# A change to a kernel

A Trainium2 kernel in Tile. Each change is traced through the code before it is run; then its result is given, and at the end why.

## The inputs

From the reference program:

~~~python
D_MODEL = 2048
BATCH = 1
SEQ = 256
DEPTH = 1
DEC_BATCH = 1
DEC_SEQ = 1024
PAST_LEN = 128
N_MEM = 256
D_MIX = D_MODEL
EPS = 1e-6
SSD_WIDTH = D_MIX // 2
SSD_HEAD_DIM = 64
SSD_HEADS = SSD_WIDTH // SSD_HEAD_DIM
SSD_GROUPS = 2
SSD_STATE = 128
SSD_CHUNK = 128
D_CONV = 5
CONV_CH = SSD_WIDTH + 2 * SSD_GROUPS * SSD_STATE
DT_MIN = 1e-3
DT_MAX = 1e-1
ATT_WIDTH = D_MIX // 4
ATT_HEAD_DIM = 64
ATT_HEADS = ATT_WIDTH // ATT_HEAD_DIM
ATT_KV_HEADS = 2
WINDOW = 128
BLOCK = 128
MEM_WIDTH = D_MIX - SSD_WIDTH - ATT_WIDTH
MEM_HEADS = 4
MEM_HEAD_DIM = MEM_WIDTH // MEM_HEADS
IN_SIZES = (CONV_CH, SSD_WIDTH, 2 * SSD_HEADS,
            ATT_HEADS * ATT_HEAD_DIM, ATT_KV_HEADS * ATT_HEAD_DIM, ATT_KV_HEADS * ATT_HEAD_DIM, ATT_WIDTH,
            MEM_WIDTH, MEM_WIDTH)
D_IN = sum(IN_SIZES)
kernel_name = 'hymba_bidir_ssd_swa_mem_encoder'
_drawn_inputs = setup_inputs
def setup_inputs(seed: int = 0) -> dict:
    key = jax.random.key(seed)
    ks = jax.random.split(key, 24)
    f32 = jnp.float32
    def nrm(k, shape, scale):
        return jax.random.normal(k, shape, f32) * scale
    u = jax.random.uniform(ks[8], (DEPTH, 2, SSD_HEADS), f32)
    dt0 = jnp.exp(u * (math.log(DT_MAX) - math.log(DT_MIN)) + math.log(DT_MIN))
    return {
        'x_prompt': nrm(ks[0], (BATCH, SEQ, D_MODEL), 1.0),
        'x_sample': nrm(ks[1], (DEC_BATCH, DEC_SEQ, D_MODEL), 1.0),
        'mem_prompt': nrm(ks[2], (BATCH, N_MEM, D_MODEL), 1.0),
        'mem_sample': nrm(ks[3], (DEC_BATCH, N_MEM, D_MODEL), 1.0),
        'norm_g': 1.0 + nrm(ks[4], (DEPTH, D_MODEL), 0.02),
        'w_in': nrm(ks[5], (DEPTH, D_MODEL, D_IN), D_MODEL ** -0.5),
        'conv_w': nrm(ks[6], (DEPTH, D_CONV, CONV_CH), D_CONV ** -0.5),
        'conv_b': nrm(ks[7], (DEPTH, CONV_CH), 0.02),
        'dt_bias': dt0 + jnp.log(-jnp.expm1(-dt0)),
        'a_log': jnp.log(jax.random.uniform(ks[9], (DEPTH, 2, SSD_HEADS), f32, minval=1.0, maxval=16.0)),
        'd_skip': 1.0 + nrm(ks[10], (DEPTH, SSD_HEADS), 0.02),
        'ssd_norm_g': 1.0 + nrm(ks[11], (DEPTH, SSD_WIDTH), 0.02),
        'q_norm_g': 1.0 + nrm(ks[12], (DEPTH, ATT_HEAD_DIM), 0.02),
        'k_norm_g': 1.0 + nrm(ks[13], (DEPTH, ATT_HEAD_DIM), 0.02),
        'sink': nrm(ks[14], (DEPTH, ATT_HEADS), 0.5),
        'mem_norm_g': 1.0 + nrm(ks[15], (DEPTH, D_MODEL), 0.02),
        'w_mem_kv': nrm(ks[16], (DEPTH, D_MODEL, 2 * MEM_WIDTH), D_MODEL ** -0.5),
        'mq_norm_g': 1.0 + nrm(ks[17], (DEPTH, MEM_HEAD_DIM), 0.02),
        'mk_norm_g': 1.0 + nrm(ks[18], (DEPTH, MEM_HEAD_DIM), 0.02),
        'w_out': nrm(ks[19], (DEPTH, D_MIX, D_MODEL), D_MIX ** -0.5),
    }
def setup_inputs(seed=0):
    import zlib
    import numpy as np
    out = dict(_drawn_inputs(seed))
    spreads = {}
    factors = {'norm_g': 3.399,
     'conv_b': 2.924,
     'd_skip': 8.0,
     'ssd_norm_g': 4.785,
     'q_norm_g': 8.0,
     'k_norm_g': 8.0,
     'sink': 8.0,
     'mem_norm_g': 8.0,
     'mq_norm_g': 8.0,
     'mk_norm_g': 8.0}
    for name, (base, spread) in spreads.items():
        noise = np.random.default_rng([zlib.crc32(name.encode()), seed]).standard_normal(out[name].shape)
        drawn = base * np.exp(spread * noise) if base else spread * noise
        out[name] = __import__('jax').numpy.asarray(drawn.astype(out[name].dtype))
    for name, factor in factors.items():
        out[name] = (out[name] * factor).astype(out[name].dtype)
    return out
~~~

## The kernel

This version passes the check below. Parts that the changes do not touch are left out, as marked.

~~~python
import math
from collections import deque
from contextlib import ExitStack
import concourse.bass as bass
import concourse.tile as tile
from concourse import mybir
from concourse.masks import make_identity
from concourse._compat import with_exitstack
F32 = mybir.dt.float32
F32R = mybir.dt.float32r
BF16 = mybir.dt.bfloat16
I32 = mybir.dt.int32
U32 = mybir.dt.uint32
AF = mybir.ActivationFunctionType
ALU = mybir.AluOpType
AX = mybir.AxisListType
P = 128
D = 2048
KT = D // P
NT = 10
NS = 8
EPS = 1e-6
HP = (30, 100, 100)
# ... lines 24 to 30 stand in the diff
FAR = 1e30
UNITS = (0, 8, 1, 9, 2, 10, 3, 11, 4, 12, 5, 13, 6, 7)
PAIRS = ('za0', 'za1', 'zm0', 'zm1', 'y0', 'y1', 'm0', 'm1', 'x0', 'x1', 'x2', 'x3', 'x4', 'x5')
C_X, C_Z, C_DT, C_Q, C_K, C_V, C_ZA, C_MQ, C_ZM = 0, 1536, 2560, 2592, 3104, 3232, 3360, 3872, 4384
R_G, R_MG, R_SG, R_CB, R_CW, R_N = 0, 16, 32, 40, 52, 112
@with_exitstack
def hymba_encoder_kernel(
    ctx: ExitStack,
    tc: tile.TileContext,
    x_prompt, x_sample, mem_prompt, mem_sample, dt_bias, a_log, d_skip, q_norm_g, k_norm_g, sink,
    mq_norm_g, mk_norm_g, x_turned, mem_turned, w_in_laid, w_in_pairs, w_mem_laid, w_out_laid, w_out_pairs, vecs,
    y_first, y_turned,
):
    nc = tc.nc
    V, A, G, T, S = nc.vector, nc.scalar, nc.gpsimd, nc.tensor, nc.sync
    x_prompt, x_sample, mem_prompt, mem_sample = x_prompt[0], x_sample[0], mem_prompt[0], mem_sample[0]
    def xrow(t):
# ... lines 48 to 51 left out
    xp = ctx.enter_context(tc.tile_pool(name="xp", bufs=1))
    wp = ctx.enter_context(tc.tile_pool(name="wp", bufs=3))
    rp = ctx.enter_context(tc.tile_pool(name="rp", bufs=2))
    ev = ctx.enter_context(tc.tile_pool(name="ev", bufs=2))
    sm = ctx.enter_context(tc.tile_pool(name="sm", bufs=2))
    early, beside = ExitStack(), ExitStack()
    fin = early.enter_context(tc.tile_pool(name="early", bufs=1))
    acc = ctx.enter_context(tc.tile_pool(name="acc", bufs=5, space=bass.MemoryType.PSUM))
    mix = ctx.enter_context(tc.tile_pool(name="mix", bufs=3, space=bass.MemoryType.PSUM))
    dr = ctx.enter_context(tc.tile_pool(name="dr", bufs=1, space=bass.MemoryType.DRAM))
    def const(shape, name, dtype=F32):
        return cp.tile(shape, dtype, tag=name, name=name)
    def lconst(shape, name, dtype=F32):
        return cl.tile(shape, dtype, tag=name, name=name)
    def psum(name):
        return mix.tile([P, 512], F32, tag="mix", name=name)
    identr = const([P, P], "identr", F32R)
    ident = identr.bitcast(F32)
    one = const([P, 1], "one")
    V.memset(one, 1.0)
    ones = one.broadcast_to([P, P])
    mhalf = const([P, 16], "mhalf")
    V.memset(mhalf, -0.5)
    whole = rp.tile([P, 640], F32, tag="ch", name="whole", bufs=CH)[:, :P]
# ... lines 76 to 82 stand in the diff
    xbc_d = dram([12, P, NT * P], "xbc_d")
    z_d = [[dram([P, 512], f"z{c}_{t}") for t in range(NT)] for c in range(2)]
    zT_d = [[dram([P, 4, 640], f"zT{c}_{g}") for g in range(2)] for c in range(2)]
    yT_d = dram([P, 4, 640], "yT")
    q_d = [dram([P, 512], f"q_{t}") for t in range(NT)]
    mq_d = [dram([P, 512], f"mq_{t}") for t in range(NT)]
    mT_d = dram([P, 4, 640], "mT")
# ... lines 90 to 95 stand in the diff
    mr_d = [dram([P, 512], f"mr_{i}") for i in range(4)]
    mv_d = dram([P, 4, 512], "mv_d")
    def rsqrt(dst, src, scale, n):
        G.tensor_scalar(out=dst, in0=src, scalar1=scale, scalar2=EPS, op0=ALU.mult, op1=ALU.add)
        G.tensor_tensor(out=dst, in0=dst, in1=mhalf[:, :n], op=ALU.pow)
    def hv(ap, n=8):
        return ap.rearrange("p (h d) -> p h d", h=n)
    def hb(ap, n, d):
        return ap.unsqueeze(2).broadcast_to([P, n, d])
    lanes = (deque(), deque())
    turn = [0]
    done = set()
    def queue(lane, fn, ts):
        for t in ts:
            lanes[lane].append(((fn.__name__, t), fn(t)))
    marks = []
    def step(lane):
        name, gen = lane[0]
        try:
            with ExitStack() as st:
                for ins in marks:
                    st.enter_context(tc.issue_after(ins))
                next(gen)
        except StopIteration:
            lane.popleft()
            done.add(name)
    owed = [0.0, 0.0]
    def pump(rates):
        for i in range(2):
            owed[i] = owed[i] + rates[i] if lanes[i] else 0.0
        while max(owed) >= 1:
            i = turn[0] ^ 1
            i = turn[0] = i if owed[i] >= 1 else i ^ 1
            owed[i] -= 1
            if lanes[i]:
                step(lanes[i])
    def need(fn, ts):
# ... lines 133 to 138 stand in the diff
    def new_quad(q):
        cur["H", q] = xp.tile([P, 4, 640], F32R, tag=f"xH{q}", name=f"xH{q}")
        cur["L", q] = xp.tile([P, 4, 640], F32R, tag=f"xL{q}", name=f"xL{q}")
    def fill_direct(q, j, src, gain=None, n=640, norm=False):
        ch = rp.tile([P, 640], F32, tag="ch", name="chd", bufs=CH)[:, :n]
        last_load[0] = S.dma_start(ch, src)
        yield
        if j == 0:
# ... lines 147 to 153 stand in the diff
            V.tensor_sub(l, ch, h.bitcast(F32))
        else:
            A.activation(h, ch, AF.Copy, scale=gain)
            V.scalar_tensor_tensor(out=l, in0=ch, scalar=gain, in1=h.bitcast(F32), op0=ALU.mult, op1=ALU.subtract)
        yield
    def wsplit(raw, h, l):
        a = A.activation(h, raw, AF.Copy)
        b = V.tensor_sub(l, raw, h.bitcast(F32))
        marks[:] = a.ins, b.ins
    def w_laid(src, n):
        def load(k, raw):
            S.dma_start(raw, src[k])
        return load, n
    def laid_in(name):
        o, n, tok_ = W_AT[name]
        flat = w_in_laid[o:o + D * n]
        return flat.rearrange("(k p c) -> k p c", p=P, c=n if tok_ else 512)
# ... lines 171 to 178 left out
    def block_tok(w, nt, evac, before_last=None, feats=range(KT), places=range(KT)):
        load, n = w
        ps = [acc.tile([P, 512], F32, tag="acc", name="acc") for _ in range(nt)]
# ... lines 182 to 209 left out
    def block_feat(name, evac):
        ps = [[acc.tile([P, 512], F32, tag="acc", name="acc") for _ in range(2)] for _ in range(2)]
# ... lines 212 to 242 left out
    def ev_gate(c, base):
        def f(i, ps):
            z = ev.tile([P, 512], F32, tag="evt" if i % 2 else "evu", name="zs")
            A.activation(z, ps, AF.Tanh, scale=0.5)
            V.scalar_tensor_tensor(out=z, in0=z, scalar=1.0, in1=ps, op0=ALU.add, op1=ALU.mult)
            S.dma_start(z_d[c][base + i], z)
        return f
    def ev_gateT(c, grp, f0):
        def f(fc, ps):
            z = ev.tile([P, 640], F32, tag="evu", name="zs")
            for b in range(2):
                zb, p = z[:, b * 320:b * 320 + 320], ps[b][:, :320]
                A.activation(zb, p, AF.Tanh, scale=0.5)
                V.scalar_tensor_tensor(out=zb, in0=zb, scalar=1.0, in1=p, op0=ALU.add, op1=ALU.mult)
            S.dma_start(zT_d[c][grp][:, f0 + fc, :], z)
        return f
    def ev_raw(dst, base):
        def f(i, ps):
            z = ev.tile([P, 512], F32, tag="evt" if i % 2 else "evu", name="qs")
            A.activation(z, ps, AF.Copy)
            S.dma_start(dst[base + i], z)
        return f
    def ev_dtkv(base):
        def f(i, ps):
            t = base + i
            r = ev.tile([P, P], F32, tag="evt" if i % 2 else "evu", name="kraw")
            A.activation(r, ps[:, 32:160], AF.Copy)
# ... lines 270 to 274 left out
    def some_left():
        with ExitStack() as st:
            for ins in marks:
                st.enter_context(tc.issue_after(ins))
            left.popleft()()
    def conv_work(grp, fc, u):
        n = 646 if grp else 638
        cw = [vec[:, R_CW + k * 12 + fc:R_CW + k * 12 + fc + 1] for k in range(5)]
        c = []
        def first_tap():
            c.append(ev.tile([P, 650], F32, tag="evt", name="c")[:, :n])
            A.activation(c[0], u[:, :n], AF.Identity, scale=cw[0], bias=vec[:, R_CB + fc:R_CB + fc + 1])
        def tap(k):
            if grp == 0 and k == 2:
                V.tensor_copy(carry[:, fc, :], u[:, 638:642])
            V.scalar_tensor_tensor(out=c[0], in0=u[:, k:k + n], scalar=cw[k], in1=c[0], op0=ALU.mult, op1=ALU.add)
        def silu():
            A.activation(u[:, :n], c[0], AF.Tanh)
        def last():
            V.scalar_tensor_tensor(out=u[:, :n], in0=u[:, :n], scalar=1.0, in1=c[0], op0=ALU.add, op1=ALU.mult)
            if grp == 0:
# ... lines 296 to 307 left out
    def ev_conv(grp, f0):
        us = []
        def f(fc, ps):
# ... lines 311 to 315 left out
            A.activation(u[:, 4:324], ps[0][:, :320], AF.Copy)
            A.activation(u[:, 324:388], ps[1][:, :64], AF.Copy)
            A.activation(u[:, 392:648], ps[1][:, 64:320], AF.Copy)
            us.append(u)
            if len(us) == 2:
                left.extend(conv_two(*[conv_work(grp, f0 + i, us[i]) for i in range(2)]))
        return f
    def ev_out(c0):
        def f(t, ps):
            if t in (0, 3):
                yt = rp.tile([P, 640], F32, tag="ch", name="yt", bufs=CH)[:, :512]
# ... lines 327 to 332 left out
    def w2(name):
        return mp.tile([P, 512], F32, tag="wa", name=name, bufs=WA)
    def ev_mk(i, ps):
        kr = ev.tile([P, 512], F32, tag="evt" if i % 2 else "evu", name="mkr")
        A.activation(kr, ps, AF.Copy)
        S.dma_start(mr_d[i], kr)
    def ev_mv(i, ps):
        o = ev.tile([P, 512], F32, tag="evt" if i % 2 else "evu", name="mvo")
        A.activation(o, ps, AF.Copy)
        S.dma_start(mv_d[:, i, :], o)
    def mk_prep(i):
# ... lines 344 to 350 left out
        A.activation(sq, kr, AF.Square, scale=rm)
        V.reduce_sum(out=ss, in_=hv(sq, 4), axis=AX.X)
# ... lines 353 to 356 left out
        V.scalar_tensor_tensor(out=hv(kr, 4), in0=hv(kr, 4), scalar=rm, in1=hb(r, 4, P), op0=ALU.mult, op1=ALU.mult)
# ... lines 358 to 360 left out
        ps = psum("pmk")
# ... lines 362 to 364 left out
        if i < 2:
            A.activation(mkH[:, :, c], hv(ps, 4), AF.Copy)
            V.tensor_sub(mkL[:, :, c], hv(ps, 4), mkH[:, :, c].bitcast(F32))
        else:
            o = w2("mko")
            A.activation(o, ps, AF.Copy)
            S.dma_start(mk_d[:, :, c], hv(o, 4))
        yield
    def mem_values(b):
# ... lines 374 to 376 left out
        for a in range(2):
            V.tensor_scalar(out=mv[:, a, :], in0=mv[:, a, :], scalar1=rx[:, 10 + 2 * b + a:11 + 2 * b + a],
                            scalar2=None, op0=ALU.mult)
        yield
    def mem_swap(_):
        for b in range(2):
# ... lines 383 to 385 left out
            A.activation(hh, hv(k, 2), AF.Copy)
            V.tensor_sub(mkL[:, 2 * b:2 * b + 2, :], hv(k, 2), hh.bitcast(F32))
        yield
    def k_prep(t):
# ... lines 390 to 395 left out
        V.reduce_sum(out=ss, in_=hv(sq, 2), axis=AX.X)
# ... lines 397 to 402 left out
        kh = mp.tile([P, 4, 2, 64], F32R, tag="wa", name="kh", bufs=WA)
        for d in range(2):
            A.activation(kh[:, 0:2, d, :], r3, AF.Copy)
# ... lines 406 to 409 left out
        ps = psum("pk")
        kf = kh.rearrange("p a b d -> p (a b d)")
        for a in range(4):
            T.transpose(ps[:, a * P:(a + 1) * P].bitcast(F32R), kf[:, a * P:(a + 1) * P], identr)
# ... lines 414 to 416 left out
        A.activation(kL[:, :, c], hv(ps[:, 256:], 2), AF.Copy)
# ... lines 418 to 422 left out
    def dt_prep(t0):
        grp = t0 // 5
# ... lines 425 to 427 left out
        wj, dd = [a[:, t6:t6 + 5, :].rearrange("p t h -> p (t h)") for a in (wj_all, dd_all)]
        t5 = lambda a: a.rearrange("p (t h) -> p t h", t=5)
        x = flat(dt_all)
        e, s = [mp.tile([P, 512], F32, tag="xs", name=n, bufs=2)[:, :160] for n in "es"]
        w, l = [mp.tile([P, 512], F32, tag="ya", name=n, bufs=2)[:, :160] for n in "wl"]
        V.scalar_tensor_tensor(out=e, in0=x, scalar=-1.0, in1=x, op0=ALU.mult, op1=ALU.min)
        A.activation(e, e, AF.Exp)
        V.tensor_scalar(out=s, in0=e, scalar1=2.0, scalar2=None, op0=ALU.add)
        V.reciprocal(out=s, in_=s)
        V.tensor_mul(s, s, e)
        V.tensor_mul(w, s, s)
        V.tensor_scalar(out=e, in0=w, scalar1=1.0 / 17, scalar2=None, op0=ALU.mult)
        for c in (15, 13, 11, 9, 7, 5, 3):
            V.scalar_tensor_tensor(out=e, in0=e, scalar=1.0 / c, in1=w, op0=ALU.add, op1=ALU.mult)
        V.scalar_tensor_tensor(out=e, in0=e, scalar=1.0, in1=s, op0=ALU.add, op1=ALU.mult)
        V.tensor_scalar(out=e, in0=e, scalar1=2.0, scalar2=None, op0=ALU.mult)
        V.scalar_tensor_tensor(out=x, in0=x, scalar=0.0, in1=e, op0=ALU.max, op1=ALU.add)
# ... lines 445 to 448 left out
        V.tensor_scalar(out=w, in0=x, scalar1=1e-30, scalar2=None, op0=ALU.max)
        V.tensor_scalar(out=l, in0=w.bitcast(I32), scalar1=math.log(2.0) / 2 ** 23, scalar2=-126.957 * math.log(2.0),
                        op0=ALU.mult, op1=ALU.add)
# ... lines 452 to 457 left out
        ps = psum("pacs")
# ... lines 459 to 462 left out
        ac = wb("ac", shape=(P, 512))
        A.activation(ac[:, :320], ps[:, :320], AF.Copy)
        for _ in range(2):
            A.activation(s, l, AF.Exp)
# ... lines 467 to 471 left out
            V.scalar_tensor_tensor(out=l, in0=d, scalar=2.0, in1=l, op0=ALU.mult, op1=ALU.add)
        A.activation(flat(eacs_all), ac[:, 0:160], AF.Exp)
        A.activation(flat(cd_all), ac[:, 160:320], AF.Exp)
        V.tensor_sub(wj, l, ac[:, 0:160])
        V.tensor_add(dd, wj, ac[:, 160:320])
        A.activation(dd, dd, AF.Exp)
        yield
        ps = psum("pact")
        T.transpose(ps[:, :P], ac[:, 0:128], ident)
        T.transpose(ps[:32, P:2 * P], ac[:, 128:160], ident)
        acT = wb("acT", shape=(P, 512))
        A.activation(acT[:, :P], ps[:, :P], AF.Copy)
        A.activation(acT[:32, P:2 * P], ps[:32, P:2 * P], AF.Copy)
        S.dma_start(ac_d[grp][0:P, :], acT[:, :P])
        S.dma_start(ac_d[grp][P:160, :], acT[:32, P:2 * P])
        yield
    def attn(t):
        lo, hi = (0, NS) if t < NS else (NS, NT)
# ... lines 490 to 494 left out
        grp, ti = divmod(t, 5)
# ... lines 496 to 502 left out
        V.reduce_sum(out=ss, in_=hv(sq), axis=AX.X)
        r = sm.tile([P, 8], F32, tag="s8", name="qr", bufs=4)
        rsqrt(r, ss, 1.0 / 64, 8)
        G.tensor_tensor(out=r, in0=r, in1=steep, op=ALU.mult)
        for _ in range(3):
# ... lines 508 to 512 left out
        for b in range(2):
            qh = mp.tile([P, 4, 2, 64], F32R, tag="wa", name="qh", bufs=WA)
            qb = q3[:, 4 * b:4 * b + 4, :]
            A.activation(qh[:, :, 0, :], qb, AF.Copy)
            V.tensor_sub(qh[:, :, 1, :], qb, qh[:, :, 0, :].bitcast(F32))
            yield
            ps = psum("pq")
            qf = qh.rearrange("p a b d -> p (a b d)")
            for a in range(4):
                T.transpose(ps[:, a * P:(a + 1) * P].bitcast(F32R), qf[:, a * P:(a + 1) * P], identr)
            o = mp.tile([P, 512], F32R, tag="qT", name="qT", bufs=2)
            A.activation(o, ps, AF.Copy)
            qT.append(o)
        z = w2("za")
        S.dma_start(hv(z, 4), zT_d[0][grp][:, :, tc_])
# ... lines 528 to 530 left out
        def scores(rr):
            lg = mp.tile([P, 2, 385], F32, tag="lg", name="lg", bufs=2)
            G.tensor_copy(lg[:, :, nk:nk + 1], ns8[:, rr, :].unsqueeze(2))
            nm = sm.tile([P, 2], F32, tag="m2", name="nm", bufs=10)
            for kv in range(2):
                h = 4 * kv + rr
                ps = psum("psc")
                st = qT[kv][:, rr * P:(rr + 1) * P]
                T.matmul(ps[:, :nk], st, kT[:, kv, s0 * P:s0 * P + nk], start=True, stop=False)
                T.matmul(ps[:, :nk], st, kL[:, kv, s0 * P:s0 * P + nk], start=False, stop=True)
                V.tensor_tensor_reduce(out=lg[:, kv, :nk], in0=pdist[:, d0:d0 + nk], in1=ps[:, :nk], scale=2.0 ** -(h + 1),
                                       scalar=nsink[:, h:h + 1], op0=ALU.add, op1=ALU.min, accum_out=nm[:, kv:kv + 1])
            den = sm.tile([P, 2], F32, tag="m2", name="den", bufs=10)
            for kv in range(2):
                A.activation(lg[:, kv, :nk + 1], lg[:, kv, :nk + 1], AF.Exp, scale=-1.0, bias=nm[:, kv:kv + 1],
                             accum_out=den[:, kv:kv + 1])
            V.reciprocal(out=den, in_=den)
            for kv in range(2):
                V.tensor_scalar(out=lg[:, kv, :nk], in0=lg[:, kv, :nk], scalar1=den[:, kv:kv + 1], scalar2=0.5,
                                op0=ALU.mult, op1=ALU.mult)
            state_[rr] = lg
        def turn_(rr):
            lg = state_.pop(rr)
            if rr % 2 == 0:
                state_["pT"] = mp.tile([P, 2, 2, 384], F32, tag="pT", name="pT", bufs=1)
            pT = state_["pT"]
            for kv in range(2):
                pt = psum("ppt")
                for a in range(na):
                    T.transpose(pt[:, a * P:(a + 1) * P], lg[:, kv, a * P:(a + 1) * P], ident)
                A.activation(pT[:, kv, rr % 2, :nk], pt[:, :nk], AF.Copy)
        oT = w2("oT")
        def values(half):
            pT = state_.pop("pT")
            po = psum("po")
# ... lines 566 to 593 left out
        S.dma_start(oT_d[0][grp][:, :, tc_], hv(oT, 4))
    def mem_attn(t):
        grp, ti = divmod(t, 5)
        tc_ = slice(ti * P, (ti + 1) * P)
        qr = mp.tile([P, 512], F32R, tag="wa", name="mq", bufs=WA)
        q = qr.bitcast(F32)
        if grp == 0:
# ... lines 601 to 604 left out
        def turned():
            ps = psum("pmq")
            for h in range(4):
                T.transpose(ps[:, h * P:(h + 1) * P].bitcast(F32R), qr[:, h * P:(h + 1) * P], identr)
            return ps
        tok_ = turned() if grp == 0 else q
# ... lines 611 to 613 left out
        V.reduce_sum(out=ss, in_=hv(sq, 4), axis=AX.X)
# ... lines 615 to 617 left out
        feat_ = q if grp == 0 else turned()
        qh = mp.tile([P, 512], F32R, tag="qT", name="mqh", bufs=2)
        A.activation(qh, feat_, AF.Copy)
        ql = mp.tile([P, 512], F32R, tag="qT", name="mql", bufs=2)
        V.tensor_sub(ql, feat_, qh.bitcast(F32))
        z = w2("zm")
        S.dma_start(hv(z, 4), zT_d[1][grp][:, :, tc_])
# ... lines 625 to 627 left out
        def scores(hp):
            ps = psum("pms")
# ... lines 630 to 638 left out
            V.scalar_tensor_tensor(out=m, in0=m, scalar=-1.0, in1=r[:, 2 * hp:2 * hp + 2], op0=ALU.mult, op1=ALU.mult)
            pr = mp.tile([P, 512], F32, tag="lg", name="mpr", bufs=2)
            den = sm.tile([P, 2], F32, tag="m2", name="mden", bufs=10)
            for j in range(2):
                A.activation(pr[:, j * 256:(j + 1) * 256], ps[:, j * 256:(j + 1) * 256], AF.Exp,
                             scale=r[:, 2 * hp + j:2 * hp + j + 1], bias=m[:, j:j + 1], accum_out=den[:, j:j + 1])
            V.reciprocal(out=den, in_=den)
            for j in range(2):
                c = slice(j * 256, (j + 1) * 256)
                V.tensor_scalar(out=pr[:, c], in0=pr[:, c], scalar1=den[:, j:j + 1], scalar2=0.5,
                                op0=ALU.mult, op1=ALU.mult)
            st_[hp] = pr
        def turn_(hp):
            pr = st_[hp]
            pt = psum("pmt")
            for a in range(4):
                T.transpose(pt[:, a * P:(a + 1) * P], pr[:, a * P:(a + 1) * P], ident)
            if hp == 0:
                st_["pT"] = mp.tile([P, 2, 768], F32, tag="pT", name="mpT", bufs=1)
            pT = st_["pT"][:, hp, :512]
            A.activation(pT, pt, AF.Copy)
            st_[hp] = pT
        oT = w2("moT")
        def values(hp):
            pT = st_.pop(hp)
            po = psum("pmo")
# ... lines 665 to 683 left out
        S.dma_start(oT_d[1][grp][:, :, tc_], hv(oT, 4))
        yield
    def wb(name, dtype=F32, shape=(P, 512)):
        return mp.tile(list(shape), dtype, tag="wb", name=name, bufs=WBB)
    def ssd_up(t):
        first = t in (0, NS)
        last = t in (NS - 1, NT - 1)
        tok = slice(t * P, (t + 1) * P)
        bcr = mp.tile([P, 4, P], F32R, tag="bc", name="bc", bufs=1)
# ... lines 693 to 695 left out
        for g in range(2):
            x = wb("xc", F32R, shape=(P, 4, P))
            S.dma_start(x.bitcast(F32), xbc_d[4 * g:4 * g + 4, :, tok].rearrange("f p c -> p f c"))
            xc.append(x)
        for _ in range(6 if t == 0 else 8 if t == 4 else 3):
            yield
        ps = psum("pcb")
        for g in range(2):
            T.matmul(ps[:, g * P:(g + 1) * P], bc[:, g, :], bc[:, 2 + g, :], start=True, stop=True)
            T.transpose(ps[:, 256 + g * P:256 + (g + 1) * P].bitcast(F32R), bcr[:, g, :], identr)
        bth = mp.tile([P, 2, P], F32R, tag="btok", name="bth", bufs=1)
        btl = mp.tile([P, 2, P], F32R, tag="btl", name="btl", bufs=1)
        V.tensor_copy(bth, hv(ps[:, 256:512], 2))
        V.tensor_sub(btl, hv(ps[:, 256:512], 2), bth.bitcast(F32))
        cb = mp.tile([P, 2, P], F32, tag="cb", name="cb", bufs=1)
        A.activation(cb, hv(ps[:, :256], 2), AF.Copy)
        yield
        cd2 = wb("cd2", shape=(P, 2, P))
        V.tensor_mul(cd2, cb, ident.unsqueeze(1).broadcast_to([P, 2, P]))
        cbd = sm.tile([P, 2], F32, tag="s2", name="cbd", bufs=4)
        V.reduce_sum(out=cbd, in_=cd2, axis=AX.X)
        dco = sm.tile([P, 16], F32, tag="dco", name="dco", bufs=2)
        for g in range(2):
            c = slice(8 * g, 8 * g + 8)
            V.scalar_tensor_tensor(out=dco[:, c], in0=dt_all[:, t, 16 + 8 * g:24 + 8 * g], scalar=cbd[:, g:g + 1],
                                   in1=dskip[:, c], op0=ALU.mult, op1=ALU.add)
        mts = {}
        rows_ = {}
        def rows(q):
            rf = mp.tile([P, 512], F32, tag="rf", name="rf", bufs=2)
            mt = mp.tile([P, 512], F32, tag="rb", name="rb", bufs=RBB)
            r0 = 32 * (t % 5) + 4 * q
            for d, r in enumerate((rf, mt)):
                S.dma_start(r, ac_d[t // 5][r0 + 16 * d:r0 + 16 * d + 4, :]
                            .rearrange("h c -> (h c)").partition_broadcast(P))
            rows_[q] = rf, mt
        xsT = []
        for g in range(2):
            ps = psum("pxs")
            for j in range(4):
                T.transpose(ps[:, j * P:(j + 1) * P].bitcast(F32R), xc[g][:, j, :], identr)
            xt = mp.tile([P, 512], F32, tag="xs", name="xs", bufs=2)
            V.tensor_copy(xt, ps)
            xsT.append(xt)
# ... lines 740 to 744 left out
        ya = []
        for g in range(2):
            c = slice(g * 512, (g + 1) * 512)
            a = mp.tile([P, 512], F32, tag="ya", name="ya", bufs=2)
            ya.append(a)
            rows(g)
            if not last:
                xf = wb("xf")
                V.tensor_mul(hv(xf), hv(xsT[g]), hb(dd_all[:, (t + 1) % 6, 8 * g:8 * g + 8], 8, 64))
                fh = wb("fh", F32R)
                A.activation(fh, xf, AF.Copy)
            if not first:
                pf = psum("pyf")
# ... lines 758 to 760 left out
            if not last:
                fl = wb("fl", F32R)
                V.tensor_sub(fl, xf, fh.bitcast(F32))
            if not first:
                xb = wb("xb")
                V.tensor_mul(hv(xb), hv(xsT[g]), hb(dd_all[:, (t + 1) % 6, 16 + 8 * g:24 + 8 * g], 8, 64))
                bh = wb("bh", F32R)
                A.activation(bh, xb, AF.Copy)
            yield
            if not last:
                ps = psum("pst")
# ... lines 772 to 775 left out
                    V.tensor_copy(state[:, c], ps)
                else:
                    V.tensor_mul(hv(state[:, c]), hv(state[:, c]), hb(cd_all[:, t, 8 * g:8 * g + 8], 8, 64))
                    V.tensor_add(state[:, c], state[:, c], ps)
                yield
            if not first:
                bl = wb("bl", F32R)
                V.tensor_sub(bl, xb, bh.bitcast(F32))
                yield
                ps = psum("pst")
                into(ps, g, bh, bl)
                st = wb("st")
                A.activation(st, ps, AF.Copy)
                S.dma_start(sb_d[t][:, c], st)
                yield
        def expo(q):
            for d, r in enumerate(rows_[q]):
# ... lines 793 to 818 stand in the diff
        yield
        yield
        choose(0)
        expo(1)
        rows(2)
# ... lines 824 to 853 stand in the diff
        if "y" in last_y:
            t, ys, rs = last_y.pop("y")
            for g in range(2):
                V.tensor_scalar(out=ys[g], in0=ys[g], scalar1=rs[:, g:g + 1], scalar2=None, op0=ALU.mult)
                last_y[g] = t, ys[g]
    def turn_ssd(g):
        if g in last_y:
            t, y = last_y.pop(g)
            ps = psum("pr")
            for j in range(4):
                T.transpose(ps[:, j * P:(j + 1) * P], y[:, j * P:(j + 1) * P], ident)
            o = mp.tile([P, 512], F32, tag="rb", name="so", bufs=RBB)
            A.activation(o, ps, AF.Copy)
            S.dma_start(oT_d[2 + g][t // 5][:, :, t % 5 * P:(t % 5 + 1) * P], hv(o, 4))
    def ssd_down(t):
        first = t in (0, NS)
        last = t in (NS - 1, NT - 1)
        tok = slice(t * P, (t + 1) * P)
        ss = sm.tile([P, 2], F32, tag="s2", name="yss", bufs=4)
        if not last:
            cc = mp.tile([P, 2, P], F32, tag="btok", name="cc", bufs=1)
            S.dma_start(cc, xbc_d[10:12, :, tok].rearrange("f p c -> p f c"))
        ld = []
        for g in range(2):
            c = slice(g * 512, (g + 1) * 512)
            y = mp.tile([P, 512], F32, tag="ya" if t % 2 else "rf", name="yd", bufs=2)
            S.dma_start(y, yp_d[t][:, c])
            if g == 0 and t < 5:
                z = mp.tile([P, 512], F32R, tag="xs", name="zd", bufs=2)
                S.dma_start(hv(z.bitcast(F32), 4), yT_d[:, :, tok])
            else:
                z = mp.tile([P, 512], F32, tag="xs", name="zd", bufs=2)
                S.dma_start(z, z_d[g][t])
            st = None
# ... lines 888 to 902 stand in the diff
                    T.transpose(z[:, j * P:(j + 1) * P].bitcast(F32R), zr[:, j * P:(j + 1) * P], identr)
            if not last:
                pf = psum("pyb")
                T.matmul(pf, cc[:, g, :], state[:, c], start=True, stop=True)
                y2 = wb("y3")
# ... lines 908 to 913 stand in the diff
                V.tensor_add(state[:, c], state[:, c], st)
# ... lines 915 to 920 stand in the diff
        G.tensor_scalar(out=rs, in0=rs, scalar1=0.5, scalar2=None, op0=ALU.mult)
        last_y["y"] = t, [x[0] for x in ld], rs
        yield
        if first:
            for _ in range(3):
                yield
            norm_ssd()
            yield
            yield
            for g in range(2):
                turn_ssd(g)
                yield
    seven = {1: (0, 0, 0), 2: (0, 1, 5), 6: (1, 1, 2), 5: (1, 0, 1), 3: (1, 2, 6), 7: (0, 3, 3), 4: (0, 2, 4)}
    raw, sums, rows = {}, {}, {}
    def seven_load(k):
        q, j = divmod(k, 4)
        raw[k] = [rp.tile([P, 640], F32, tag="ch", name=n, bufs=CH) for n in ("ra", "rb_")]
        S.dma_start(raw[k][0], oT_d[q][1][:, j, :])
        S.dma_start(raw[k][1], oT_d[2 + q][1][:, j, :])
    def seven_sums(k):
        a, b = raw[k]
        A.activation(b, b, AF.Copy, scale=vec[:, R_SG + k:R_SG + k + 1])
        a, b = hv(a, 2), hv(b, 2)
        t, u = sums[k] = [fin.tile([P, 2, 320], F32, tag="tt", name="tt", bufs=4) for _ in range(2)]
# ... lines 945 to 947 left out
    def in_two(k, c, src):
        h, l = [x[:, c] for x in rows[k]]
        A.activation(h, src, AF.Copy)
        V.tensor_sub(l, src, h.bitcast(F32))
    def seven_rows(k):
        if k < 4:
            rows[k] = [fin.tile([P, 7, 320], F32R, tag=f"{n}{k}", name=n, bufs=1) for n in ("rH", "rL")]
        else:
            rows[k] = [xp.tile([P, 8, 320], F32R, tag=f"x{n}{k - 4}", name=f"r{n}") for n in "HL"]
        a, b = raw.pop(k)
# ... lines 958 to 962 left out
    for k in range(8):
        at = 2 * k - 5 if k < 4 else 4 * k - 13 if k < 7 else 13
        end = 16 if k == 7 else at
        for j, f, args in ((at - 2, seven_load, ()), (at, seven_sums, ()), (end, seven_rows, ()),
                           (end + 1, seven_split, (0,)), (end + 2, seven_split, (1,))):
            plan.setdefault(j, []).append((f, k) + args)
    def beside_step(j):
        with ExitStack() as st:
            for ins in marks:
                st.enter_context(tc.issue_after(ins))
            for f, *args in sorted(plan.get(j, ()), key=lambda x: (x[0] is seven_load, x[1])):
                f(*args)
    def ev_pair(u):
        r0, r1 = [ev.tile([P, 2, 320], F32, tag=n, name="yr") for n in ("evt", "evu")]
        w = rp.tile([P, 2, 320], F32, tag="ch", name="yu", bufs=CH)
        rows_ = [slice(c, c + P) for c in (u * P, D // 2 + u * P)]
        for r, c in zip((r0, r1), rows_):
# ... lines 980 to 982 left out
        def f(p, ps):
            if p == 1:
                A.activation(w[:, 0], ps, AF.Copy)
# ... lines 986 to 994 left out
            elif p == 3:
                add(r0[:, 1], ps, r0[:, 1])
                S.dma_start(hv(y_turned[rows_[0], :], 2), r0)
            elif p == 7:
                add(r1, ps.unsqueeze(1).broadcast_to([P, 2, 320]), r1)
                S.dma_start(y_turned[rows_[1], 320:], r1[:, 1])
            else:
                add(r1[:, 0], ps, r1[:, 0])
                S.dma_start(y_turned[rows_[1], :320], r1[:, 0])
        return f
    ahead = []
    def weight_sums(src, i):
        if i >= 8 * src.shape[0]:
            return
        if i == 0 and src is w_in_pairs:
            raw = fin.tile([P, 512], F32, tag="xst", name="wraw0")
# ... lines 1011 to 1015 left out
        with tc.high_priority(offset=HP[2]):
            sums = fin.tile([P, 384], F32, tag="ws", name="ws", bufs=3)
# ... lines 1018 to 1022 left out
        ahead.append((raw, sums))
    def block_pair(src, u, rows_of, begin, lead=1):
        ps = {p: (acc.tile([P, 512], F32, tag="acc", name="acc") if i < 5 else psum("accm"))[:, :320]
              for i, p in enumerate(seven)}
        parts = {}
        for k in range(8):
            weight_sums(src, 8 * u + k + lead)
            with tc.high_priority(offset=HP[2]):
                raw, sums = ahead.pop(0)
                h = [wp.tile([P, 512], F32R, tag="wh", name="wh", bufs=WB),
                     fin.tile([P, 384], F32R, tag="sh", name="sh", bufs=3)]
                l = [wp.tile([P, 512], F32R, tag="wl", name="wl", bufs=WB),
                     fin.tile([P, 384], F32R, tag="sl", name="sl", bufs=3)]
# ... lines 1036 to 1053 left out
            yield k
    def rows_out(k, p, c):
        return [x[:, c] for x in rows[k]]
    tt = {}
    def rows_in(k, p, c):
        if c in (1, 2, 3, 4):
            return [x[:, {1: 0, 3: 1, 4: 2, 2: 3}[c]] for x in tt[k]]
        q, m = divmod(k if p == 1 else k + 8, 4)
        return [cur[n, q][:, m, 320 * (p == 3):320 * (p == 3) + 320] for n in "HL"]
    def p_load(k):
        raw[k] = [rp.tile([P, 640], F32, tag="ch", name=n, bufs=CH) for n in ("ra", "rb_")]
        for i in range(2):
            r = k + 8 * i
            S.dma_start(raw[k][i], x_turned[0, r * P:(r + 1) * P, :])
    def p_fill(k):
        for i, x in enumerate(raw[k]):
            q, j = divmod(k + 8 * i, 4)
# ... lines 1071 to 1077 stand in the diff
    def p_sums(k):
        a, b = [hv(x, 2) for x in raw[k]]
        for o, x, y in ((a[:, 0], a[:, 1], a[:, 0]), (a[:, 1], b[:, 1], a[:, 1]), (b[:, 1], b[:, 1], a[:, 0]),
                        (b[:, 0], b[:, 0], b[:, 1])):
            V.tensor_sub(o, x, y)
    def p_split(k):
        tt[k] = h, l = [fin.tile([P, 4, 320], F32R, tag=f"{n}{k}", name=n) for n in ("tH", "tL")]
        for i, x in enumerate(raw.pop(k)):
            c = slice(2 * i, 2 * i + 2)
            A.activation(h[:, c], hv(x, 2), AF.Copy)
            V.tensor_sub(l[:, c], hv(x, 2), h[:, c].bitcast(F32))
    p_plan = {}
    for k in range(8):
        at = (9, 12, 15, 17, 20, 22, 25, 27)[k]
        sums_at = (at + 1, 32, 34)[max(0, k - 5)]
        for j, f in ((at - 2, p_load), (at, p_fill), (sums_at, p_sums), (sums_at + 1, p_split)):
            p_plan.setdefault(j, []).append((f, k))
    def p_step(j):
        if j == 9:
            need(x_rows, [0])
        with ExitStack() as st:
            for ins in marks:
                st.enter_context(tc.issue_after(ins))
# ... lines 1101 to 1104 left out
    def ev_seven(kind, f0):
        work, o = (conv_left, 2) if kind is None else (turned_left if kind is mT_d else gate_left, 0)
        def begin(u):
            if kind is None:
                tiles = [rp.tile([P, 650], F32, tag="ch", name="u", bufs=CH) for _ in range(2)]
                for x in tiles:
                    V.memset(x[:, :2], 0.0)
            else:
                tiles = [ev.tile([P, 650], F32, tag="evu", name="r") for _ in range(2)]
            r0, r1 = [hv(x[:, o:o + 640], 2) for x in tiles]
            w = None
            def f(p, ps):
                nonlocal w
                if p == 1:
                    w = fin.tile([P, 2, 320], F32, tag="xst", name="yu")
                    A.activation(w[:, 0], ps, AF.Copy)
# ... lines 1121 to 1135 left out
    def conv_left(_, f0, us):
# ... lines 1137 to 1142 left out
    def gate_left(dst, f0, rs):
        th = []
        def tanhs():
            for r in rs:
                th.append(ev.tile([P, 640], F32, tag="evt", name="th"))
                A.activation(th[-1], r[:, :640], AF.Tanh, scale=0.5)
        def last(i):
            V.scalar_tensor_tensor(out=th[i], in0=th[i], scalar=1.0, in1=rs[i][:, :640], op0=ALU.add, op1=ALU.mult)
            S.dma_start(dst[:, f0 + i, :], th[i])
        return [tanhs, lambda: last(0), lambda: last(1)]
    def stats(tiles, place, ahead=4, group=None):
# ... lines 1154 to 1156 left out
        for g in range(0, n, group):
            m = min(group, n - g)
            for i in range(m + ahead):
                if i >= ahead:
# ... lines 1161 to 1163 left out
                    x = pieces.pop(g + i - ahead)
# ... lines 1165 to 1175 left out
    def x_stats(_):
        yield from stats([(xrow(t), t) for t in range(5)],
                         lambda i: ev.tile([P, 512], F32, tag="evt" if i % 2 else "evu", name="xst"))
    def stage_stats():
        yield from stats([(mrow(i), 10 + i) for i in range(4)] + [(xrow(t), t) for t in range(5, 10)],
                         lambda i: fin.tile([P, 512], F32, tag="xst", name="sst"), ahead=1, group=3)
    def run(gen, rates, after=None, hold=0, lag=2, extra=None):
        for k in gen:
            if after is not None and k % 4 == 3:
                pend.extend(after(k // 4))
            if hold:
                for _ in range(2 if k < KT - 4 else 0):
                    if pend:
                        u = pend.popleft()()
                        next(u)
                        next(u)
            else:
                if loaded and (len(loaded) == lag or not pend or k >= KT - 4):
                    next(loaded.popleft())
                if pend and k < KT - 4:
                    loaded.append(pend.popleft()())
                    next(loaded[-1])
            if k >= hold:
                pump(rates)
            if extra is not None:
                extra(k)
    def part(fn, *a, **kw):
        return lambda: fn(*a, **kw)
# ... lines 1204 to 1215 stand in the diff
            need(x_rows, [grp])
            return [part(fill_direct, q, j, x_turned[grp, (4 * q + j) * P:(4 * q + j + 1) * P, :],
                         gain=vec[:, R_G + 4 * q + j:R_G + 4 * q + j + 1], norm=True) for j in range(4)]
        return f
    def refill_o(grp):
        def f(q):
            need((attn, mem_attn, ssd_down, ssd_down)[q], range(grp * 5, grp * 5 + 5))
            return [part(fill_direct, q, j, oT_d[q][grp][:, j, :],
                         gain=None if q < 2 else vec[:, R_SG + 4 * (q - 2) + j:R_SG + 4 * (q - 2) + j + 1])
                    for j in range(4)]
        return f
    def refill_mem(q):
        return [part(fill_direct, (0, 2, 1, 3)[q], j, mem_turned[(4 * q + j) * P:(4 * q + j + 1) * P, :],
                     gain=vec[:, R_MG + 4 * q + j:R_MG + 4 * q + j + 1], n=512) for j in range(4)]
    def distances(_):
        disti = mp.tile([P, 512], I32, tag="wa", name="disti", bufs=WA)[:, :384]
        dist = w2("dist")[:, :384]
# ... lines 1233 to 1236 left out
        V.scalar_tensor_tensor(out=dist, in0=dist, scalar=-1.0, in1=dist, op0=ALU.mult, op1=ALU.max)
# ... lines 1238 to 1245 left out
    def vectors(_):
# ... lines 1247 to 1252 left out
        for _ in range(4):
            yield
        V.scalar_tensor_tensor(out=gq, in0=gq, scalar=64 ** -0.5, in1=gk, op0=ALU.mult, op1=ALU.mult)
        V.scalar_tensor_tensor(out=gm, in0=gm, scalar=P ** -0.5, in1=gmk, op0=ALU.mult, op1=ALU.mult)
        yield
        V.tensor_scalar(out=nsink, in0=nsink, scalar1=-1.0, scalar2=None, op0=ALU.mult)
        for h in range(8):
            G.memset(steep[:, h:h + 1], -2.0 ** (h + 1))
        A.activation(aneg, aneg, AF.Exp)
        V.tensor_scalar(out=aneg, in0=aneg, scalar1=-1.0, scalar2=None, op0=ALU.mult)
        yield
    vec = const([P, R_N], "vec")
    A.dma_start(vec, vecs)
    warm = sm.tile([P, 1], F32, tag="warm", name="warm", bufs=1)
    A.activation(warm, one, AF.Exp)
    zero = ev.tile([P, 256], F32, tag="evt", name="zero")
    V.memset(zero, 0.0)
    for _ in range(5):
        T.matmul(psum("warm")[:, :256], zero[:, :P], zero, start=True, stop=True)
    first = refill_mem(0)
    for _ in first[0]():
# ... lines 1274 to 1279 left out
    V.tensor_scalar(out=vec[:, R_CB:], in0=vec[:, R_CB:], scalar1=0.5, scalar2=None, op0=ALU.mult)
    run(block_tok(w_mem_rows(1), 4, ev_mv, places=TURNED), MR[1], extra=p_step)
    def tok(name, w, evac, after=None, grp=0):
        run(block_tok(w, 5, evac), RATES[grp][name], after)
    def feat(name, b, evac, grp, after=None, extra=None):
        run(block_feat(f"{name}{b}", evac), [r / 2 for r in RATES[grp][name]], after, lag=3, extra=extra)
# ... lines 1286 to 1304 left out
    mp = beside.enter_context(tc.tile_pool(name="mp", bufs=2))
# ... lines 1306 to 1311 left out
    dt_all = lconst([P, NT, 32], "dt_all")
    eacs_all = lconst([P, NT, 32], "eacs_all")
    cd_all = lconst([P, NT, 32], "cd_all")
    wj_all = lconst([P, 6, 32], "wj_all")
# ... lines 1316 to 1330 left out
    run(block_tok(w_kv, 5, ev_dtkv(0), before_last=lambda _: need(vectors, [0])), RATES[0]["kv"], hold=5,
# ... lines 1332 to 1335 left out
    def when_done(n, then):
        told = []
        def f(k):
            for _ in range(n):
                if left:
                    some_left()
            if not left and not told:
                told.append(then())
# ... lines 1344 to 1352 left out
    def gate(name, c, after=None):
# ... lines 1354 to 1364 left out
    tok("z0", w_in_rows("z0"), ev_gate(0, 5), grp=1)
    tok("z1", w_in_rows("z1"), ev_gate(1, 5), grp=1)
# ... lines 1367 to 1369 left out
    tok("mq", w_in_rows("mq"), ev_raw(mq_d, 5), grp=1)
# ... lines 1371 to 1375 left out
    for c in range(2):
        tok("o", w_out_rows(c), ev_out(c * 512), grp=1)
    for c in range(2, 4):
        j0 = 16 * (c - 3)
        for k in block_tok(w_out_rows(c), 5, ev_out(c * 512), before_last=lambda _: beside_step(j0 + 14)):
            if j0 + k == -7:
# ... lines 1382 to 1385 left out
                fin = ctx.enter_context(tc.tile_pool(name="fin", bufs=2))
# ... lines 1387 to 1413 left out
def kernel(**inputs):
# ... lines 1415 to 1419 left out
    rows = _np.concatenate([_np.asarray(inputs['x_sample'])[0], _np.asarray(inputs['x_prompt'])[0]])
    inputs['x_turned'] = rows.reshape(2, 640, 2048).transpose(0, 2, 1)
    inputs['mem_turned'] = _np.concatenate([_np.asarray(inputs['mem_sample'])[0], _np.asarray(inputs['mem_prompt'])[0]]).T
    w = _np.asarray(inputs['w_in'])[0]
    inputs['w_in_laid'] = _np.concatenate([
        (w[:, c] if tok_ else w[:, c].reshape(8, 2, P, 256).transpose(0, 2, 1, 3)).ravel() for _, c, tok_ in _blocks()])
    at = {n: c for n, c, _ in _blocks()}
# ... lines 1427 to 1440 left out
    for name in _INS:
        a = _np.ascontiguousarray(inputs[name])
        arrays[f"in_{name}_dram"] = a
        args.append(nc.dram_tensor(f"in_{name}_dram", a.shape, _mybir.dt.from_np(a.dtype), kind="ExternalInput").ap())
    for i, (shape, dtype) in enumerate(_OUTS):
        dt = _mybir.dt.from_np(_np.dtype(dtype))
        args.append(nc.dram_tensor(f"out_{i}_dram", shape, dt, kind="ExternalOutput").ap())
# ... lines 1448 to 1452 left out
~~~

## The check

Each version is built for the chip and then run in the instruction-level simulator with its race detector on. The run must end, and the outputs must be finite and agree with the reference within bounds. A version can fail by a data race, a semaphore race, a deadlock, NaN or inf, wrong values, a read of memory that it has not written, or a refusal by the build. The simulator fills memory that was never written with NaN and refuses most reads of bytes that still belong to an earlier tile. Tile gives a tile its slot at its first write; tiles of one tag take their slots in the order in which the code first writes them, while other ready work may be reordered; a deadlock over slots is found when the kernel is built. The race detector takes semaphore waits and drains, with what follows from them, as order. Queue order serves between TensorE's matmuls and transposes, except in the row-tile case below; on another engine it does not order a compute instruction's write after an earlier compute instruction's read, whatever the distance. It also counts as data races, when nothing orders them, two engines on one PSUM bank and 32-partition quadrant, reads included; two matmuls from different row tiles of one tiling mode into one bank and quadrant; and two Pool instructions in which different Q7 cores both read or both write the same 16 partitions, the cores being counted from each operand's start partition. A wait on an engine's compute instruction covers its earlier compute instructions. Most reads of SBUF or PSUM bytes last written under another tensor's name are refused, padding included.

## Change 1, to the kernel above

~~~diff
--- before.py
+++ after.py
@@ -24,7 +24,7 @@
 MR = ((1.75, 0), (1.75, 0))
 SCR = 1024
 CH, WB, RB, WA, WBB = 4, 3, 4, 5, 4
-RBB = 3
+RBB = 4
 RATES = ({'kv': (2.0, 1.0), 'z1': (3.0, 1.6)},
          {'kv': (1.4, 1.5), 'x': (2.1, 2.15), 'q': (2.2, 2.5), 'za': (2.05, 2.5), 'z0': (2.0, 2.6),
           'z1': (1.9, 2.65), 'mq': (1.9, 2.8), 'zm': (1.9, 2.85), 'o': (1.95, 1.9)})
@@ -76,7 +76,6 @@
     make_identity(nc, whole)
     V.tensor_copy(identr, whole)
     rx = const([P, 14], "rx")
-    rbc = const([P, 640], "rbc")
     carry = const([P, 12, 4], "carry")
     def dram(shape, name):
         return dr.tile(shape, F32, tag=name, name=name)
@@ -90,6 +89,7 @@
     k_d = [dram([P, P], f"k_{t}") for t in range(NT)]
     oT_d = [[dram([P, 4, 640], f"oT{c}_{g}") for g in range(2)] for c in range(4)]
     yp_d = [dram([P, 1024], f"yp_{t}") for t in range(NT)]
+    yd_d = [dram([P, 8, P], f"yd_{t}") for t in range(NT)]
     sb_d = [dram([P, 1024], f"sb_{t}") for t in range(NT)]
     mk_d = dram([P, 4, 256], "mk_d")
     ac_d = [dram([160, P], f"ac_{g}") for g in range(2)]
@@ -133,6 +133,7 @@
         for t in ts:
             while (fn.__name__, t) not in done:
                 step(next(x for x in lanes if any(nm == (fn.__name__, t) for nm, _ in x)))
+    rbc = {}
     cur = {}
     pend, loaded = deque(), deque()
     last_load = [None]
@@ -147,7 +148,7 @@
             new_quad(q)
         h, l = cur["H", q][:, j, :n], cur["L", q][:, j, :n]
         if norm:
-            V.scalar_tensor_tensor(out=ch, in0=ch, scalar=gain, in1=rbc, op0=ALU.mult, op1=ALU.mult)
+            V.scalar_tensor_tensor(out=ch, in0=ch, scalar=gain, in1=rbc[1], op0=ALU.mult, op1=ALU.mult)
             gain = None
         if gain is None:
             A.activation(h, ch, AF.Copy)
@@ -793,26 +794,27 @@
                 for j in range(4):
                     c = slice(j * P, (j + 1) * P)
                     h = 16 * d + 4 * q + j
-                    A.activation(r[:, c], r[:, c], AF.Identity, bias=wj_all[:, (t + 1) % 6, h:h + 1])
+                    A.activation(r[:, c], r[:, c], AF.Exp, bias=wj_all[:, (t + 1) % 6, h:h + 1])
         def choose(q):
-            rf, mt = rows_[q]
+            rf, mt = rows_.pop(q)
             V.copy_predicated(hv(mt, 4), upper.bitcast(U32).unsqueeze(1).broadcast_to([P, 4, P]), hv(rf, 4))
-            A.activation(mt, mt, AF.Exp)
-        def weights(q):
-            mt = rows_.pop(q)[1]
             V.tensor_mul(hv(mt, 4), hv(mt, 4), cb[:, q // 2, :].unsqueeze(1).broadcast_to([P, 4, P]))
             mts[q] = mt
-        def diag(g):
-            py = psum("py")
-            for h in range(8):
-                mt = mts[2 * g + h // 4]
-                T.matmul(py[:, h * 64:h * 64 + 64], mt[:, (h % 4) * P:(h % 4 + 1) * P],
-                         xsT[g][:, h * 64:h * 64 + 64], start=True, stop=True)
+        def diag():
+            py = [psum("py") for _ in range(2)]
+            for h in range(16):
+                g, c, j = h // 8, h % 8 // 2, h % 2
+                T.matmul(py[g][j * 64:j * 64 + 64, c * P:(c + 1) * P], xsT[g][:, (h % 8) * 64:(h % 8) * 64 + 64],
+                         mts[h // 4][:, (h % 4) * P:(h % 4 + 1) * P], start=True, stop=True)
+            for g in range(2):
+                o = wb("yo")
+                A.activation(o, py[g], AF.Copy)
+                S.dma_start(yd_d[t][:, 4 * g:4 * g + 4, :], hv(o, 4))
+        def skip(g):
             sk = wb("sk") if not first else ya[g]
             V.tensor_mul(hv(sk), hv(xsT[g]), hb(dco[:, 8 * g:8 * g + 8], 8, 64))
             if not first:
                 V.tensor_add(ya[g], ya[g], sk)
-            V.tensor_add(ya[g], ya[g], py)
             S.dma_start(yp_d[t][:, g * 512:(g + 1) * 512], ya[g])
         expo(0)
         yield
@@ -824,30 +826,26 @@
         yield
         yield
         yield
-        weights(0)
         choose(1)
-        yield
         expo(2)
         yield
-        weights(1)
-        yield
-        diag(0)
+        yield
+        skip(0)
+        rows(3)
+        yield
         choose(2)
-        rows(3)
-        yield
-        yield
-        yield
-        weights(2)
+        yield
         yield
         expo(3)
+        skip(1)
+        yield
         yield
         yield
         choose(3)
         yield
-        weights(3)
-        yield
-        yield
-        diag(1)
+        yield
+        yield
+        diag()
         yield
     last_y = {}
     def norm_ssd():
@@ -888,15 +886,23 @@
             if not first:
                 st = state[:, c] if last else wb("st2")
                 S.dma_start(st, sb_d[t][:, c])
-            ld.append((y, z, st))
+            d = mp.tile([P, 4, P], F32R, tag="rb", name="ydT", bufs=RBB)
+            S.dma_start(d.bitcast(F32), yd_d[t][:, 4 * g:4 * g + 4, :])
+            ld.append((y, z, st, d))
+        def diag_in(g):
+            ps = psum("pd")
+            for j in range(4):
+                T.transpose(ps[:, j * P:(j + 1) * P].bitcast(F32R), ld[g][3][:, j, :], identr)
+            V.tensor_add(ld[g][0], ld[g][0], ps)
         yield
         yield
         yield
         norm_ssd()
+        diag_in(0)
         yield
         for g in range(2):
             c = slice(g * 512, (g + 1) * 512)
-            y, z, st = ld[g]
+            y, z, st, _ = ld[g]
             if g == 0 and t < 5:
                 zr, z = z, psum("pz")
                 for j in range(4):
@@ -908,6 +914,8 @@
                 V.tensor_mul(hv(y2), hv(pf), hb(eacs_all[:, t, 16 + 8 * g:24 + 8 * g], 8, 64))
                 V.tensor_add(y, y, y2)
             V.tensor_mul(y, y, z)
+            if g == 0 and t < 5:
+                z = wb("zq")
             A.activation(z, y, AF.Square, scale=0.5, accum_out=ss[:, g:g + 1])
             if not first and not last:
                 V.tensor_mul(hv(state[:, c]), hv(state[:, c]), hb(cd_all[:, t, 16 + 8 * g:24 + 8 * g], 8, 64))
@@ -915,6 +923,7 @@
             yield
             turn_ssd(g)
             if g == 0:
+                diag_in(1)
                 yield
         rs = sm.tile([P, 2], F32, tag="s2", name="yrs", bufs=4)
         rsqrt(rs, ss, 1.0 / 512, 2)
@@ -1071,7 +1080,7 @@
             if j == 0:
                 new_quad(q)
             g_ = R_G + k + 8 * i
-            V.scalar_tensor_tensor(out=x, in0=x, scalar=vec[:, g_:g_ + 1], in1=rbc, op0=ALU.mult, op1=ALU.mult)
+            V.scalar_tensor_tensor(out=x, in0=x, scalar=vec[:, g_:g_ + 1], in1=rbc[0], op0=ALU.mult, op1=ALU.mult)
             h, l = cur["H", q][:, j, :], cur["L", q][:, j, :]
             A.activation(h, x, AF.Copy)
             V.tensor_sub(l, x, h.bitcast(F32))
@@ -1204,12 +1213,14 @@
     def x_rows(grp):
         yield
         yield
+        rbc[grp] = fin.tile([P, 640], F32, tag="rbc", name="rbc") if grp == 0 else \
+            mp.tile([P, 640], F32, tag="lg", name="rbc", bufs=2)
         for o, n in ((0, 4), (4, 1)):
             ps = psum("prx")
             for i in range(n):
                 t = 5 * grp + o + i
                 T.matmul(ps[:, i * P:(i + 1) * P], rx[:, t:t + 1].broadcast_to([P, P]), ident, start=True, stop=True)
-            V.tensor_copy(rbc[:, o * P:(o + n) * P], ps[:, :n * P])
+            V.tensor_copy(rbc[grp][:, o * P:(o + n) * P], ps[:, :n * P])
         yield
     def refill_x(grp):
         def f(q):
~~~

### Trace

1. Hunks in diff order.
 - `RBB` goes from 3 to 4: tag "rb" of `mp` gains one [P,512] F32 slot, 2048 bytes per partition.
 - The constant `rbc` [P,640] leaves; `rbc = {}` replaces it.
 - DRAM tiles `yd_d[t]` [P,8,P] are new.
 - `fill_direct` reads `rbc[1]`.
 - `expo` uses Exp in place of Identity; `choose` now selects and multiplies by `cb`; `weights` is gone.
 - `diag` makes the transposed product into two "mix" tiles, evacuates to "wb" and stores to `yd_d`; `skip` writes `yp_d`.
 - The tail of `ssd_up` is reordered.
 - `ssd_down` loads `yd_d` into "rb", transposes it and adds it; the Square output moves from PSUM to "zq".
 - `p_fill` reads `rbc[0]`; `x_rows` allocates in `fin` (grp 0) or in `mp` tag "lg" (grp 1).

2. Space. Before `mp` opens, 2560 bytes leave the constants and 2560 enter `fin`: net 0. While `mp` is open: minus 2560, plus 2048. "lg" is sized 2*385*4 = 3080 bytes, so 2560 fits in it. There is no growth.

3. Tail of `ssd_up`. The call order is expo 0, choose 0, expo 1, rows 2, choose 1, expo 2, skip 0, rows 3, choose 2, expo 3, skip 1, choose 3, diag. `rows(0)` and `rows(1)` come in the g loop. Every `expo(q)` follows `rows(q)` and precedes the `rows_.pop(q)` in `choose(q)`. "rf" has 2 slots: `rows(2)` follows `choose(0)`, the last reader of rf 0, and `rows(3)` follows `choose(1)`. "rb": mt 0 to 3 stay alive until `diag()`, which is exactly 4 slots. With 3 slots mt 3 could never have started, so the constant matches the new lifetime.

4. Exp before the selection. Are the rejected entries dangerous? `V.tensor_sub(wj, l, ac[:, 0:160])` makes the bias log dt minus the cumulative sum, so the exponent is ac_i - ac_j + log dt_j. In the causal half it is bounded; in the rejected half ac_i - ac_j is positive. With `a_log` up to log 16 and the norm gain scaled by 3.399, a sum over 128 tokens can reach hundreds, so Exp may give +inf in fp32.
 Do these values travel? In `mt` the places under `upper` are replaced by `copy_predicated` from `rf`; in `rf` the rejected places are never copied. The multiplication by `cb` comes after the selection, so inf * 0 cannot arise, and the outputs receive no inf. The selected values equal the earlier ones, since Exp commutes with selection. What remains is whether an inf in a scratch tile counts. The stated condition is that outputs be finite, so this stays as a risk and not as a finding.

5. `diag` geometry. For h=0: g=0, c=0, j=0; output partitions 0-63, columns 0-127. For h=1 partitions 64-127, same columns. For h=9: g=1, c=0, j=1. For h=15: g=1, c=3, j=1, columns 384-511. lhsT is `xsT[g]` [128,64], rhs is [128,128], so out[d,i] = sum over j' of x[j',d] m[j',i], the transpose of the old product. The feature is (2c+j)*64+d = c*128 + (j*64+d), that is block c, partition j*64+d.
 Column starts 0 and 64 are legal by the Trainium skill's TensorE page. All have K=128, so one row tile. Does `start=True` of h=2 harm h=0? The PSUM page says it clears bits over the bank's written quadrants and not the data; no product accumulates across instructions with another, so all 512 columns on 128 partitions survive. Closed.

6. Evacuation and round trip. ScalarE copies `py[g]` into "yo"; the store to `yd_d[t][:, 4 * g:4 * g + 4, :]` matches `hv(o, 4)`. `ssd_down` loads the same slice, and `diag_in` transposes block j into columns j*P, giving [token, c*128+p], which is the layout of `y`. Destination and source are both F32R in the transpose, as its check of dtypes needs. The add has one PSUM input. Tile tracks the DRAM dependency by the tile's name. `yp_d` now carries skip plus forward state only; for `first`, `sk` is `ya[g]` itself, written whole by the multiply before the store.

7. `diag_in` calls: `diag_in(0)` precedes the loop; `diag_in(1)` runs at the end of the g=0 trip, before y[1] is used. Each is called once per t, `first` and `last` included. The tuple of four is unpacked with `st, _`, and `x[0] for x in ld` remains y.

8. "rb" in `ssd_down`: first writes are ydT0, ydT1 (DMA), then so0, so1 from `turn_ssd`. Four slots hold all four even if none were freed; the earlier ones fall free through `diag_in` or the store. In the `first` flush two more come after releases. No wait points forward.

9. "wb" with 4 slots: st2 0, st2 1, y3, zq at most in the g=0 trip; y3 ends at `V.tensor_add(y, y, y2)` and zq after the Square, so the g=1 trip finds slots. In `ssd_up` "sk" dies at its add, and two "yo" follow. "zq" is [P,512] SBUF for an F32 [P,512] input; legal. It also shortens the hold on "pz".

10. "mix" with 3 slots: `diag` holds two at once. py[0] is complete after h=7 and its copy waits only for ScalarE. The third slot serves the other lane. `block_pair` holds two "accm", but `ssd_up` needs `mp`, which opens after the lines that begin the paired work; whether any overlap exists sits in left-out lines.

11. `rbc[1]` in "lg". The attention's `scores` uses the same two slots. Can it lock? `rbc[1]` is first written before its readers, the fills, and these need "ch" loads and xp quads, freed by projection matmuls. None waits for a score, so a delayed second lg gets its slot after the fills at the latest. It is delay, not a cycle, on the printed lines.

12. `rbc[0]` and keys. `p_step(9)` calls `need(x_rows, [0])` before the first `p_fill` at 9; `fin` is then the early pool. `refill_x` calls `need(x_rows, [grp])` before its fills; `fill_direct` names group 1 only. Group 0 is filled by `p_fill`. That `refill_x` is called only for 1, and that `x_rows(1)` passes its second yield only after `mp` opens, rest on left-out lines. Both writes, columns 0-511 and 512-639, cover all 640 before a read.

13. Weighing. Layout, slots, space and names agree. The riskiest new access is the early Exp with rejected infinities; `V.copy_predicated` before the multiplication closes it for the outputs. Second is the "lg" share, closed by the fills not depending on attention. The forecast is that the version passes, with an objection to intermediate infinities as the chief alternative.

Verdict before the run: it passes the check (chance of passing: 64 in 100).

### Result

The version produced NaN or inf.

~~~text
NonfiniteError: dt.float32@rf_7019_set:[[512, 128], [1, 128]]_acted has 652 nonfinite elements, 3.9794921875%
~~~

## Trying a fix

Step 4 of the trace found this: `expo` applies Exp to rejected places too. The message names an activation on a 128-column head slice of `rf`; 652 of its 16384 elements, 3.979 percent, overflowed. `mt` passes through the same line. Exp must follow the selection in `choose`.

~~~diff
--- before.py
+++ after.py
@@ -795,8 +795,9 @@
                     c = slice(j * P, (j + 1) * P)
                     h = 16 * d + 4 * q + j
-                    A.activation(r[:, c], r[:, c], AF.Exp, bias=wj_all[:, (t + 1) % 6, h:h + 1])
+                    A.activation(r[:, c], r[:, c], AF.Identity, bias=wj_all[:, (t + 1) % 6, h:h + 1])
         def choose(q):
             rf, mt = rows_.pop(q)
             V.copy_predicated(hv(mt, 4), upper.bitcast(U32).unsqueeze(1).broadcast_to([P, 4, P]), hv(rf, 4))
+            A.activation(mt, mt, AF.Exp)
             V.tensor_mul(hv(mt, 4), hv(mt, 4), cb[:, q // 2, :].unsqueeze(1).broadcast_to([P, 4, P]))
             mts[q] = mt
~~~

`Identity` only adds a finite bias, and the Exp in `choose` sees only the selected exponents, as in the passing version. The multiply by `cb` still follows it. No tile is added: four "rb" slots still hold `mt` 0 to 3 until `diag`, and `rf` ends at the selection. The remaining risk is a fault in the new `diag`, the `yd_d` round trip or `diag_in`, which the first stop may have hidden; their traced layout and slots agree. Chance of passing: 85 in 100.

The patched version passed the check.

The run confirms that selecting before Exp clears the nonfinite result and that the new `diag` and the `yd_d` round trip pass in the simulator; the patched version was not run on a chip. It cures the overflow at its source. It gives up the Exp fused with its bias in `expo`, which costs one more activation per `choose`. A clamp of the exponents before Exp was another possible cure.

## Why change 1 failed

The rule comes from the check, which lists "NaN or inf" among its failures: a nonfinite element in an activation's result stops the run, even in a scratch tile. Before change 1 the order protected these lines: `expo` only added the bias, and Exp ran after `V.copy_predicated`, on selected exponents that do not grow.

On a chip only the checker's objection would be missing: `copy_predicated` overwrites the bad places of `mt` and never copies those of `rf`, and the multiply by `cb` follows.

The trace in hindsight. Step 4 reached the right lines, said that the sum "can reach hundreds" and that Exp "may give +inf in fp32", then set this aside with "The stated condition is that outputs be finite". The check lists "NaN or inf" as a failure of its own, without limiting it to outputs, so an overflow already judged possible should have decided the forecast.

The size could have been pressed further. `a_log` goes up to log 16, so a head near the top, with the term log dt_j of about -3.1 counted, needs a mean dt of only about 0.045 over 128 tokens to pass 88.7, where fp32 Exp overflows; `DT_MAX` is 0.1 before the projection adds its spread. Step 13 repeats the error by letting the later selection close the risk "for the outputs".

Step 3's remark that with 3 slots mt 3 "could never have started" does not follow. The readers of mt 0 in `diag` are the matmuls of h = 0 to 3, which do not need mt 3, and ready work may be reordered, so its slot could have come free first.

To carry over. When a change moves an exponential ahead of the mask or selection that discards some of its arguments, bound the exponent over the discarded ones too. This checker reports an inf that an activation writes in a scratch tile even if no output ever uses it.
